# A change to a kernel

A Trainium2 kernel in raw Bass. Each change is traced through the code before it is run; then its result is given, and at the end why.

## The inputs

From the reference program:

~~~python
D_MODEL = 1024
BATCH = 1
SEQ = 512
DEPTH = 1
ATTN_WIDTH = D_MODEL // 2
ATTN_HEAD_DIM = 64
ATTN_QK_DIM = ATTN_HEAD_DIM // 2
ATTN_HEADS = ATTN_WIDTH // ATTN_HEAD_DIM
POOL_WIDTH = D_MODEL // 4
POOL_WINDOWS = (2, 4, 8, 16)
POOL_GROUPS = len(POOL_WINDOWS)
POOL_GROUP_DIM = POOL_WIDTH // POOL_GROUPS
CONV_WIDTH = D_MODEL // 4
CONV_GROUPS = 4
CONV_K = 3
MIX_WIDTH = ATTN_WIDTH + POOL_WIDTH + CONV_WIDTH
IN_WIDTH = 3 * ATTN_WIDTH + POOL_WIDTH + 3 * CONV_WIDTH
D_FF = ((8 * D_MODEL // 3 + 255) // 256) * 256
Q_BLOCK = 128
EPS = 1e-6
N_MEM = 256
BLOCK = 128
FOX_HEADS = 8
FOX_HD = 64
SWA_HEADS = 8
SWA_KV_HEADS = 2
SWA_HD = 64
WINDOW = 128
MEM_HEADS = 4
MEM_HD = 128
N_BRANCH = 3
PEER_HEADS = 8
N_KEYS = 128
N_EXPERTS = N_KEYS * N_KEYS
PEER_QD = 256
PEER_TOPK = 16
PEER_CHUNK = 128
NEG_INF = -1e30
FOX_W = FOX_HEADS * FOX_HD
SWA_W = SWA_HEADS * SWA_HD
SWA_KV_W = SWA_KV_HEADS * SWA_HD
MEM_W = MEM_HEADS * MEM_HD
_drawn_inputs = setup_inputs
def setup_inputs(seed=0):
    out = dict(first_inputs(seed))
    for name, value in second_inputs(seed + 1).items():
        if name != "x":
            out[name + "_2"] = value
    return out
def setup_inputs(seed=0):
    import zlib
    import numpy as np
    out = dict(_drawn_inputs(seed))
    spreads = {}
    factors = {'lambda_q1': 8.0,
     'lambda_k1': 8.0,
     'lambda_q2': 5.238,
     'lambda_k2': 8.0,
     'norm1_g_2': 5.862,
     'b_gate_2': 8.0,
     'fox_q_g_2': 8.0,
     'fox_k_g_2': 8.0,
     'swa_q_g_2': 8.0,
     'swa_k_g_2': 8.0,
     'swa_sinks_2': 37.2,
     'mem_norm_g_2': 8.0,
     'mem_q_g_2': 8.0,
     'mem_k_g_2': 8.0,
     'norm2_g_2': 40.035}
    for name, (base, spread) in spreads.items():
        noise = np.random.default_rng([zlib.crc32(name.encode()), seed]).standard_normal(out[name].shape)
        drawn = base * np.exp(spread * noise) if base else spread * noise
        out[name] = jnp.asarray(drawn.astype(out[name].dtype))
    for name, factor in factors.items():
        out[name] = (out[name] * factor).astype(out[name].dtype)
    return out
~~~

## The kernel

This version passes the check below. Parts that the changes do not touch are left out, as marked.

~~~python
from contextlib import ExitStack
import concourse.bass as bass
from concourse import mybir
P = 128
T = 512
QT = T // P
D = 1024
KD = D // P
DFF = 2816
FT = DFF // P
FFN_GROUPS = (8, 8, 6)
# ... lines 12 to 17 stand in the diff
TOPK = 16
CANDS = TOPK + 7 * 8 + 8
EPS = 1e-6
NEG_INF = -1e30
LAMBDA_INIT = 0.2
SLAB = 2048
PARTS = 4
PART = SLAB // PARTS
N_ADA = 6 * D // 256
ADA_FIRST = 8
ADA_LATER_AT = 10
# ... lines 29 to 38 left out
U_AT = HEADS + U_PICKS
# ... lines 40 to 59 left out
N_COLS = 0
# ... lines 61 to 72 left out
class Taken:
# ... lines 74 to 76 left out
    def take(self, sem, k=1):
        self.count[sem.name] = self.count.get(sem.name, 0) + k
        self.eng.wait_ge(sem, self.count[sem.name])
def build(nc, x_in, stream, cols_in, tables_in, mem_in, keys_in, u_rows, v_rows, out):
    g_dram = nc.dram_tensor("gates_dram", [GB, P, KEYS, GT], F32, kind="Internal").ap()
    gelu_dram = nc.dram_tensor("gelu_dram", [PAIRS, P, 2, TD], F32, kind="Internal").ap()
    with ExitStack() as ctx:
        def sb(name, shape, dt=F32):
            return ctx.enter_context(nc.sbuf_tensor(name, shape, dt))
        def sem(name):
            return ctx.enter_context(nc.semaphore(name))
        X = sb("X", [P, KD, T])
        with nc.sbuf_tensor("A_plain", [P, KD, T], F32) as A_plain:
            pass
        A_hi = sb("A_hi", [P, KD, T], F32R)
        with nc.sbuf_tensor("A_lo_plain", [P, KD, T], F32) as A_lo_plain:
            pass
        A_lo = sb("A_lo", [P, KD, T], F32R)
        with nc.sbuf_tensor("B_plain", [P, KD, T], F32) as B_plain:
            pass
        B_hi = sb("B_hi", [P, KD, T], F32R)
        with nc.sbuf_tensor("B_lo_plain", [P, KD, T], F32) as B_lo_plain:
            pass
        B_lo = sb("B_lo", [P, KD, T], F32R)
        raw = sb("raw", [P, 2, SLAB])
        with nc.sbuf_tensor("W_plain", [P, 4, SLAB], F32) as W_plain:
# ... lines 103 to 105 left out
        tab = sb("tab", [P, 512])
        ident_r = sb("ident_r", [P, P], F32R)
        col = sb("col", [P, N_COLS])
        wf_hi = sb("wf_hi", [P, KD, HEADS], F32R)
# ... lines 110 to 119 stand in the diff
            size = 1
            for n in shape:
                size *= n
            v = arena[:, start:start + size]
            if len(shape) == 2:
                v = v.rearrange("p (a b) -> p a b", b=shape[1])
            if len(shape) == 3:
                v = v.rearrange("p (a b c) -> p a b c", b=shape[1], c=shape[2])
            return v
        ident, mean_all, mean_64, mean_128 = (tab[:, i * P:(i + 1) * P] for i in range(4))
        def c_(name, i=0, n=1):
            a = COL_AT[name][0] + i
            return col[:, a:a + n]
        S = [at(512 * i, 512) for i in range(8)]
        Qt, Kt = at(4096, 4, T), at(6144, 4, T)
        V = at(8192, QT, 512)
        Ot = at(10240, 4, T)
# ... lines 137 to 141 left out
        c_row = at(15396, 1024)
# ... lines 143 to 185 left out
        v_first = (N_ADA + N_MID + PAIRS) % 2
        v_hi = [W_hi[:, v_first, :], W_hi[:, 1 - v_first, :], *(B_hi[:, 4 * i:4 * i + 4, :].rearrange("p a b -> p (a b)")
                                                                for i in range(2))]
        v_lo = [W_lo[:, v_first, :], W_lo[:, 1 - v_first, :], *(B_lo[:, 4 * i:4 * i + 4, :].rearrange("p a b -> p (a b)")
# ... lines 190 to 196 stand in the diff
        slab_half, v_half = sem("slab_half"), sem("v_half")
        slab_split = sem("slab_split")
        slab_used = sem("slab_used")
        const_loaded, table_loaded = sem("const_loaded"), sem("table_loaded")
        lin_ready = [sem(f"lin_ready{i}") for i in range(4)]
        lin_free = [sem(f"lin_free{i}") for i in range(4)]
        work_ready = [sem(f"work_ready{i}") for i in range(2)]
        work_free = [sem(f"work_free{i}") for i in range(2)]
# ... lines 205 to 207 left out
        act_step, dve_step = sem("act_step"), sem("dve_step")
        lo_ready = sem("lo_ready")
        gate_ready = sem("gate_ready")
        c_loaded, c_ready = sem("c_loaded"), sem("c_ready")
        square_ready = sem("square_ready")
# ... lines 213 to 218 stand in the diff
        hi_ready = sem("hi_ready")
        exp_ready = sem("exp_ready")
        p_ready = sem("p_ready")
        values_used = sem("values_used")
        diff_ready = sem("diff_ready")
        small_ready, small_done = sem("small_ready"), sem("small_done")
# ... lines 225 to 239 left out
        NORMS = {
# ... lines 241 to 247 left out
        HEAD_NORMS = {
# ... lines 249 to 281 left out
        def p_place(kind, u, p, turn0):
            return S[2 + u % 2] if kind == "diff" and p == 0 else bank[6 + (turn0 + u) % 2][:, :]
        L_SLOTS = {_kind: [S[0], S[1]] for _kind in BRANCHES}
        L_SLOTS["diff"] = [S[0], S[1], at(12288, 512), at(12800, 512)]
        recip_counts = at(512 * 6, 1024)
# ... lines 287 to 308 stand in the diff
                load_slab(ADA_FIRST + s, s % 2)
            for s in range(ADA_FIRST, N_ADA + 2):
# ... lines 311 to 317 stand in the diff
                for j in range(2):
                    sp.wait_ge(slab_split, s + (j - 1 - N_ADA))
                    sp.dma_start(raw[:, j, :], stream[s + j, :, :]).then_inc(slab_loaded[j], 16)
            for s in range(base - tail, base):
                sp.wait_ge(slab_split, s - 1 - N_ADA)
                sp.dma_start(raw[:, s % 2, :], stream[s, :, :]).then_inc(slab_loaded[s % 2], 16)
            def value_slab(s, j):
                slot = (base + j) % 2
                sp.wait_ge(slab_split, s + (j + base - N_ADA - 1))
                sp.dma_start(raw[:, slot, :], stream[s + (base + j), :, :]).then_inc(slab_loaded[slot], 16)
            def two_pairs(s, d):
                if s + d:
                    if s:
                        sp.wait_ge(act_ready, s + 2 * d - 2)
                else:
                    for j in range(2):
                        sp.wait_ge(g_stored[j], 8 * STORES * GB)
                for j in range(2):
                    sp.wait_ge(gelu_stored[j], s * 8 + (16 * d + 16))
# ... lines 337 to 351 left out
            for n, q in enumerate((QT - 1, *range(QT - 1))):
                sp.wait_ge(x_done, 2 * n + 2)
                sp.dma_start(out[P * q:P * q + P, :], y_tok[:, q, :]).then_inc(stored, 16)
            sp.wait_ge(stored, 16 * QT)
        @block.gpsimd
        def _(pool):
            def low_of(s):
                pool.tensor_tensor(W_lo[:, s % 2, :], raw[:, s % 2, :], W_hi[:, s % 2, :].bitcast(F32), ALU.subtract)\
# ... lines 360 to 371 stand in the diff
                def high(part):
                    cols = slice(PART * part, PART * part + PART)
                    pool.tensor_copy(W_hi[:, j, cols], raw[:, j, cols]).then_inc(slab_half, 1)
                def low(part):
                    cols = slice(PART * part, PART * part + PART)
                    pool.wait_ge(slab_half, s * PARTS + (PARTS * j + part + 1))
                    return pool.tensor_tensor(W_lo[:, j, cols], raw[:, j, cols], W_hi[:, j, cols].bitcast(F32),
                                              ALU.subtract)
                pool.tensor_tensor(beat[:, :], zero[:, :], zero[:, :], ALU.add)
                high(0)
                for part in range(1, PARTS):
                    high(part)
                    low(part - 1)
                low(PARTS - 1).then_inc(slab_split, 1)
            pool.memset(zero[:, :], 0.0).then_inc(zero_ready, 1)
            pool.wait_ge(zero_ready, 1)
# ... lines 388 to 397 stand in the diff
                for j in range(2):
                    split(s, j)
# ... lines 400 to 429 left out
        def _(pe):
            take = Taken(pe).take
            at_ = {"slab": 0, "lin": 0, "work": 0, "turn": 0, "values": 0}
            ready_in = [0, 0, 0, 0]
            mm = pe.matmul
# ... lines 435 to 448 left out
                tile_signal.append((slab_used, at_["slab"]))
                last.then_inc(slab_used, 1)
            def work():
                n = at_["work"]
                at_["work"] += 1
                if n >= 2:
                    pe.wait_ge(work_free[n % 2], n // 2)
                return n % 2
# ... lines 457 to 462 left out
            def slab():
# ... lines 464 to 479 left out
            def features_on_partitions(which, n_slabs, kts=KD, n=T, beside=iter(())):
                for _ in range(n_slabs):
                    slot = slab()
                    for m in range(2):
                        b = lin()
                        last = product(bank[b][:, 0:n], [(w_tile(slot, 256 * k + P * m), act_tile(which, k, 0, n))
# ... lines 486 to 496 stand in the diff
                        lh, ll = w_tile(slots[i // per_slab], stride * k + P * (i % per_slab))
                        rh, rl = act_tile(which, k)
                        mm(bank[b][:, :], lh, rh, start=k == ks[0], stop=False, skip_group_check=True)
                        mm(bank[b][:, :], lh, rl, start=False, stop=False, skip_group_check=True)
                        last = mm(bank[b][:, :], ll, rh, start=False, stop=k == ks[-1], skip_group_check=True)
                        if k == ks[-1]:
                            if i % per_slab < per_slab - 1:
                                lin_done(last, b)
                            else:
                                tile_signal.append((slab_used, at_["slab"] - n_slabs + 1 + i // per_slab))
                                last.then_inc(slab_used, 1)
            def tokens_on_partitions(which, n_slabs, blocks, first=0, width=256, beside=iter(())):
                for _ in range(n_slabs):
                    if width == 256:
                        slot = slab()
                    else:
                        slot = (N_ADA + at_["slab"] - 1) % 2
                    for q in range(blocks):
                        b = lin()
                        last = product(bank[b][:, 0:width], [(act_tile(which, k, P * q, P),
# ... lines 517 to 531 stand in the diff
                    b = work()
                    mm(bank[4 + b][:, 0:n], mean, S[g % 2][:, 0:n], start=True, stop=True).then_inc(work_ready[b], 1)
                g = 0
                for name in names:
                    tiles, n, mean, _ = HEAD_NORMS[name]
                    for _ in tiles:
                        yield mean_of(g, mean, n)
                        g += 1
            def attention(kind):
# ... lines 541 to 545 left out
                def scores(u):
                    h, q = us[u]
                    if kind == "fox" and q == 0:
                        b = work()
                        mm(bank[4 + b][:, :], ident[0:HEADS, h:h + 1].to_broadcast([HEADS, P]), c_heads,
                           start=True, stop=True, skip_group_check=True).then_inc(work_ready[b], 1)
                    for p in range(a["parts"]):
                        b = work()
                        w = P * (a["k1"](q) - a["k0"](q))
                        if kind == "diff":
                            rows = slice(64 * (h % 2) + 32 * p, 64 * (h % 2) + 32 * p + 32)
                            queries, keys_ = act_tile("B", h // 2, P * q, P), act_tile("A", h // 2)
                            product(bank[4 + b][:, :], [([x[rows, :] for x in queries], [x[rows, :] for x in keys_])])\
                                .then_inc(work_ready[b], 1)
                            continue
                        last = mm(bank[4 + b][:, 0:w], a["q"](h, p)[:, P * q:P * q + P],
                                  a["k"](h, p)[:, P * a["k0"](q):P * a["k1"](q)], start=True, stop=kind != "fox",
                                  skip_group_check=True)
                        if kind == "fox":
                            last = mm(bank[4 + b][:, w - P:w], ident, causal, start=False, stop=True,
                                      skip_group_check=True)
                        last.then_inc(work_ready[b], 1)
# ... lines 568 to 615 left out
                for u in range(len(us) + 3):
# ... lines 617 to 620 left out
                    if 2 <= u <= len(us) + 1:
                        turns(u - 2)
                    if u >= 3:
# ... lines 624 to 629 stand in the diff
            features_on_partitions("A", 4)
            pe.wait_ge(diff_ready, 1)
            for g in range(2):
                b = work()
                for r in range(2):
                    last = mm(bank[4 + b][64 * r:64 * r + 64, :], c_("w_pool", 64 * g, 64)[64 * r:64 * r + 64, :],
                              S[g][64 * r:64 * r + 64, :], start=True, stop=True, skip_group_check=True)
                last.then_inc(work_ready[b], 1)
            tokens_on_partitions("A", 2, QT)
# ... lines 639 to 647 stand in the diff
            stage()
            for n, g in enumerate(FFN_GROUPS):
                if n == 0:
                    behind_split("A")
# ... lines 652 to 663 left out
            for br in BRANCHES:
# ... lines 665 to 673 left out
                elif br == "swa":
                    beside = head_norm("swa_q", "swa_k")
                    features_on_partitions("A", 1, beside=beside)
                    slot = slab()
                    b = lin()
                    lin_done(product(bank[b][:, :], [(w_tile(slot, 256 * k), act_tile("A", k))
                                                     for k in range(KD)]), b)
# ... lines 681 to 688 stand in the diff
                    tokens_on_partitions("B", 2, MEM // P, beside=beside)
                stage()
                attention(br)
                behind_split("B", ks=range(4), n_slabs=1, stride=512)
# ... lines 693 to 697 left out
                    last = product(bank[b][:, :], [(w_tile(slot, 512 * k + P * m), act_tile("B", k))
                                                   for k in range(4)])
# ... lines 700 to 761 left out
            first = U_AT
# ... lines 763 to 783 left out
            for q in (QT - 1, *range(QT - 1)):
                for m in range(KD):
                    last = mm(two_banks[q][:, P * m:P * m + P], X[:, m, P * q:P * q + P], ident, start=m % 4 == 0, stop=False,
                              skip_group_check=True)
# ... lines 788 to 817 left out
        def _(act):
            take = Taken(act).take
            at_ = {"tile": 0, "work": 0, "turn": 0, "values": 0, "probs": 0}
            own = [0]
            def step(ins):
                own[0] += 1
                ins.then_inc(act_step, 1)
                act.wait_ge(act_step, own[0])
            def stage_end():
                act.drain().then_inc(act_stage, 1)
                take(dve_stage)
# ... lines 829 to 844 left out
            def root(n, to):
                w = at_["work"]
                at_["work"] += 1
                act.wait_ge(work_ready[w % 2], w // 2 + 1)
                act.activation(to[:, 0:n], bank[4 + w % 2][:, 0:n], ACT.Sqrt, bias=small[:, 0:1])\
                    .then_inc(work_free[w % 2], 1)
            def squares(name, ready=None):
                src, n, _, _, _ = NORMS[name]
                step(act.activation(small[:, 40:41], small[:, 0:1], ACT.Sqrt))
                for k in range(KD):
                    if ready:
                        ready(k)
                    if k >= 4:
                        take(square_summed)
                    act.activation(S[k % 4][:, 0:n], src[:, k, :], ACT.Square).then_inc(norm_square, 1)
# ... lines 860 to 863 left out
            def norm(name):
                src, n, _, shift, to = NORMS[name]
# ... lines 866 to 872 stand in the diff
                        take(whole_ready)
                        act.activation(A_hi[:, k, :], bank[6 + k % 2][:, :], ACT.Identity, bias=shift(k))\
                            .then_inc(hi_ready, 1)
                elif to:
                    split(KD, lambda k: bank[6 + k % 2][:, 0:n], to, n=n)
            def split(tiles, source, to, first=0, n=T):
                for k in range(tiles):
                    take(whole_ready)
                    act.activation((A_hi if to == "A" else B_hi)[:, first + k, 0:n], source(k), ACT.Copy)\
                        .then_inc(hi_ready, 1)
            def head_norm(*names, copied=()):
                tiles = [(t, HEAD_NORMS[name][1]) for name in names for t in HEAD_NORMS[name][0]]
                for i in range(len(tiles) + 1):
                    if i < len(tiles):
                        t, n = tiles[i]
                        if copied:
                            act.wait_ge(lin_free[copied[i] % 4], copied[i] // 4 + 1)
                        act.activation(S[i % 2][:, 0:n], t, ACT.Square).then_inc(square_ready, 1)
                    if i >= 1:
                        if i >= 3:
                            take(normed)
                        root(tiles[i - 1][1], S[2 + (i - 1) % 2])
                    if i == len(tiles):
                        for _ in range(min(2, len(tiles))):
                            take(normed)
                    yield
            def attention(kind):
# ... lines 900 to 906 left out
                for u in range(len(us) + 3):
                    if u < len(us):
                        h, q = us[u]
                        w = P * (a["k1"](q) - a["k0"](q))
                        for p in range(a["parts"]):
                            n = w0 + u * a["parts"] + p + (h + 1 if kind == "fox" else 0)
                            act.wait_ge(work_free[n % 2], n // 2 + 1)
# ... lines 914 to 916 left out
                            if kind == "swa":
                                act.activation(small[:, 32 + i % 4:33 + i % 4], c_("sinks", h), ACT.Exp,
                                               bias=small[:, 24 + i % 2:25 + i % 2])
                            places = len(L_SLOTS[kind])
                            act.activation(p_place(kind, u, p, turn0)[:, 0:w], L_SLOTS[kind][i % places][:, 0:w],
                                           ACT.Exp, scale=-1.0, bias=small[:, 24 + i % places:25 + i % places],
                                           accum_out=small[:, 28 + i % 4:29 + i % 4]).then_inc(exp_ready, 1)
# ... lines 924 to 940 left out
                    if kind == "diff" and u % 2 and u < len(us):
                        modulation(ADA_FIRST + u // 2)
                at_["values"] += len(us)
# ... lines 944 to 974 stand in the diff
                copy_to(pool_in[:, i, 8:8 + T])
            for i in range(2):
# ... lines 977 to 989 left out
            for c in range(2):
                for q in range(QT):
                    copy_to(V[:, q, 256 * c:256 * c + 256], width=256)
                if c == 0:
# ... lines 994 to 1006 stand in the diff
            stage_end()
            norm("ffn")
            stage_end()
            for g in FFN_GROUPS:
                for i in range(g):
# ... lines 1012 to 1014 left out
                    act.activation(B_hi[:, i, :], S[2 + i % 2], ACT.Copy).then_inc(hi_ready, 1)
# ... lines 1016 to 1027 left out
            for n_br, br in enumerate(BRANCHES):
# ... lines 1029 to 1042 left out
                if br == "fox":
# ... lines 1044 to 1046 left out
                    act.activation(forget_ln, forget_exp, ACT.Ln, bias=small[0:HEADS, 1:2]).then_inc(small_done, 1)
# ... lines 1048 to 1144 left out
            act.drain().then_inc(g_copied, 8)
# ... lines 1146 to 1152 left out
            first = U_AT
            for q, (with_tokens, between) in enumerate(U_BLOCKS):
# ... lines 1155 to 1171 left out
                for s in range(between):
                    for part in range(STORES // 2 * s, STORES // 2 * (s + 1) if s < 2 else 0):
                        store_gates(q, part)
                    gelus(first + with_tokens + s)
                first += with_tokens + between
            act.wait_ge(u_dotted, SLOTS)
# ... lines 1178 to 1184 stand in the diff
            def operand(p):
                act.wait_ge(act_ready, p + 1)
                if p >= 4:
# ... lines 1188 to 1205 left out
        def _(dve):
            take = Taken(dve).take
            at_ = {"tile": 0, "work": 0, "turn": 0, "exp": 0, "normed": 0}
            own = [0]
            def step(ins):
                own[0] += 1
                ins.then_inc(dve_step, 1)
                dve.wait_ge(dve_step, own[0])
            def stage_end():
                dve.drain().then_inc(dve_stage, 1)
                take(act_stage)
# ... lines 1217 to 1223 left out
            def work():
                w = at_["work"]
                at_["work"] += 1
                dve.wait_ge(work_ready[w % 2], w // 2 + 1)
                return w % 2, w // 2 + 1
            def root_inverse(n, to):
                w = at_["work"]
                at_["work"] += 1
                dve.wait_ge(work_free[w % 2], w // 2 + 1)
                step(dve.reciprocal(to[:, 0:n], to[:, 0:n]))
            def rest(k, source, to, first, n=T, followed=True):
                take(hi_ready)
                hi, lo = (A_hi, A_lo) if to == "A" else (B_hi, B_lo)
                ins = dve.tensor_tensor(lo[:, first + k, 0:n], source, hi[:, first + k, 0:n].bitcast(F32), ALU.subtract)
                if followed:
                    ins.then_inc(lo_ready, 1)
                    take(lo_ready)
                else:
                    step(ins)
            def norm(name, before=None):
                src, n, gain, shift, to = NORMS[name]
                w = at_["work"]
                at_["work"] += 1
# ... lines 1247 to 1255 stand in the diff
                                                 op0=ALU.mult, op1=ALU.mult).then_inc(whole_ready, 1)
                    elif k < KD:
                        dve.scalar_tensor_tensor(out=src[:, k, :], in0=src[:, k, :], scalar=gain(k), in1=root,
                                                 op0=ALU.mult, op1=ALU.mult).then_inc(x_normed, 1)
                    if to and k >= 1:
                        y = bank[6 + (k - 1) % 2][:, 0:n]
                        take(hi_ready)
                        if shift:
                            ins = dve.scalar_tensor_tensor(out=lo[:, k - 1, 0:n], in0=y, scalar=shift(k - 1),
                                                           in1=hi[:, k - 1, 0:n].bitcast(F32),
                                                           op0=ALU.add, op1=ALU.subtract)
                        else:
                            ins = dve.tensor_tensor(lo[:, k - 1, 0:n], y, hi[:, k - 1, 0:n].bitcast(F32), ALU.subtract)
                        if name == "mem":
                            step(ins)
                        else:
                            ins.then_inc(lo_ready, 1)
                            take(lo_ready)
                dve.drain().then_inc(work_free[w % 2], 1)
            def split(tiles, source, to, first=0, followed=True):
                for k in range(tiles):
                    rest(k, source(k), to, first, followed=followed)
            def head_norm(*names):
                tiles = [(t, HEAD_NORMS[name][1], HEAD_NORMS[name][3](i))
                         for name in names for i, t in enumerate(HEAD_NORMS[name][0])]
                for i, (t, n, gain) in enumerate(tiles):
                    r = S[2 + i % 2]
                    root_inverse(n, r)
                    dve.scalar_tensor_tensor(out=t, in0=t, scalar=gain, in1=r[:, 0:n], op0=ALU.mult, op1=ALU.mult)\
                        .then_inc(normed, 1)
                at_["normed"] += len(tiles)
                dve.wait_ge(normed, at_["normed"])
            def attention(kind):
# ... lines 1289 to 1292 left out
                def logits(u):
# ... lines 1294 to 1296 left out
                    if q == 0 and kind == "fox":
                        b, n = work()
                        dve.tensor_copy(ck[:, h % 2, :], bank[4 + b][:, :]).then_inc(work_free[b], 1)
# ... lines 1300 to 1303 left out
                    for p in range(a["parts"]):
# ... lines 1305 to 1311 left out
                        first, times = 3.0e38, -1.0
                        if kind == "diff":
                            bias, times = dist[:, 384 - P * q:384 - P * q + T], 2.0 ** -(h + 1)
                        elif kind == "fox":
                            bias, times = ck[:, h % 2, 0:w], 1.0
                        elif kind == "swa":
                            bias, first = swa_bias[:, h % 2, 256 - w:256], small[:, 48 + h:49 + h]
                        else:
                            bias = zero[:, :].to_broadcast([P, w])
                        dve.tensor_tensor_reduce(L, bias, s, times, first, ALU.add, ALU.min, top)\
                            .then_inc(work_free[b], 1)
                        i += 1
                def normalise(u):
# ... lines 1325 to 1332 left out
                    sums = small[:, 28 + j % 4:28 + j % 4 + parts]
# ... lines 1334 to 1338 left out
                    if kind == "diff":
                        p1 = p_place(kind, u, 1, n0)
                        step(dve.tensor_scalar(p1, p1, inv[:, 1:2], small[:, 6:7], ALU.mult, ALU.mult))
                        dve.scalar_tensor_tensor(out=S[4 + u % 2], in0=p0, scalar=inv[:, 0:1], in1=p1,
                                                 op0=ALU.mult, op1=ALU.add).then_inc(p_ready, 1)
                    else:
                        dve.tensor_scalar(S[4 + u % 2][:, 0:w], p0[:, 0:w], inv, None, ALU.mult).then_inc(p_ready, 1)
# ... lines 1346 to 1353 left out
            step(dve.memset(small[:, :], 0.0))
            dve.memset(small[:, 0:1], EPS)
            dve.memset(small[:, 1:2], 1.0)
# ... lines 1357 to 1372 stand in the diff
                step(dve.tensor_tensor(S[5][:, 32 * i:32 * i + 32], lam[:, 64 * i:64 * i + 32],
                                       lam[:, 64 * i + 32:64 * i + 64], ALU.mult))
            dve.tensor_reduce(small[:, 2:4], S[5][:, 0:64].rearrange("p (i n) -> p i n", i=2), AX, ALU.add)\
                .then_inc(small_ready, 1)
            dve.tensor_scalar(small[:, 8:12], c_("g_subln", 0, 4), 1.0 - LAMBDA_INIT, None, ALU.mult)
            dve.tensor_scalar(small[:, 16:17], c_("g_fox_q"), -(HD ** -0.5), None, ALU.mult)
# ... lines 1379 to 1403 stand in the diff
                dve.memset(conv_in[:, i, 0:1], 0.0)
                dve.memset(conv_in[:, i, 1 + T:2 + T], 0.0)
# ... lines 1406 to 1414 left out
            step(dve.drain())
            for i in range(2):
# ... lines 1417 to 1423 left out
                dve.tensor_tensor(y, y, b_gate_t[:, i, :], ALU.mult).then_inc(whole_ready, 1)
# ... lines 1425 to 1439 left out
            dve.drain().then_inc(diff_ready, 1)
            for g in range(2):
                b, n = work()
                dve.tensor_scalar(S[2 + g], bank[4 + b][:, :], c_("pool_scale", g), None, ALU.mult)\
                    .then_inc(work_free[b], 1)
                dve.wait_ge(work_free[b], n)
# ... lines 1446 to 1451 stand in the diff
            n = 2 * ADA_FIRST
# ... lines 1453 to 1462 stand in the diff
                    if gate is None:
                        tile(lambda b: dve.tensor_tensor(X[:, m, :], b[:, :], X[:, m, :], ALU.add))
                    else:
# ... lines 1466 to 1472 left out
            for g in FFN_GROUPS:
                for i in range(g):
# ... lines 1475 to 1479 left out
                    dve.drain().then_inc(whole_ready, 1)
# ... lines 1481 to 1488 left out
            for br in BRANCHES:
                skip(4)
                if br == "fox":
# ... lines 1492 to 1494 left out
                    dve.scalar_tensor_tensor(out=forget_abs, in0=forget, scalar=-1.0, in1=forget,
                                             op0=ALU.mult, op1=ALU.min).then_inc(small_ready, 1)
# ... lines 1497 to 1552 left out
            for h in range(HEADS):
                skip(2)
                for q in range(QT):
                    b, n = work()
                    c = cand[:, q % 2, :]
                    first, second = (top_v[:, q, h, TOPK * i:TOPK * i + TOPK] for i in range(2))
# ... lines 1559 to 1690 left out
    slabs = []
    def columns(w, first=0, last=None):
        for a in range(first, w.shape[1] if last is None else last, 256):
            slabs.append(_slab(w[:, a:a + 256]))
    ada = i["w_ada"][0].T.reshape(N_ADA, 2, P, D).transpose(0, 2, 1, 3).reshape(N_ADA, P, SLAB)
# ... lines 1696 to 1747 left out
        "b_ada": tiles(i["b_ada"]), "g_mix": tiles(i["g_mix"]), "g_subln": tiles(i["g_subln"]),
# ... lines 1749 to 1795 left out
~~~

## The check

Each version is built for the chip and then run in the instruction-level simulator with its race detector on. The run must end, and the outputs must be finite and agree with the reference within bounds. A version can fail by a data race, a semaphore race, a deadlock, NaN or inf, wrong values, a read of memory that it has not written, or a refusal by the build. The simulator fills memory that was never written with NaN and refuses most reads of bytes that still belong to an earlier tile.

## Change 1, to the kernel above

~~~diff
--- before.py
+++ after.py
@@ -12,6 +12,7 @@
 HEADS = 8
 HD = 64
 BUSY = 3
+HEAD_BUSY = 4
 MEM = 256
 MEM_HEADS = 4
 KEYS = 128
@@ -110,10 +111,11 @@
         wf_lo = sb("wf_lo", [P, KD, HEADS], F32R)
         mod = sb("mod", [P, 48])
         gs = sb("gs", [P, 2, KD])
-        small = sb("small", [P, 56])
+        small = sb("small", [P, 88])
         zero = sb("zero", [P, 1])
         beat = sb("beat", [P, 1])
         arena = sb("arena", [P, ARENA])
+        roots = small[:, 56:88]
         two_banks = [ctx.enter_context(nc.psum_tensor(f"banks{2 * i}", [P, 1024], F32)) for i in range(4)]
         bank = [two_banks[i // 2][:, 512 * (i % 2):512 * (i % 2) + 512] for i in range(8)]
         def at(start, *shape):
@@ -190,7 +192,7 @@
                                                                 for i in range(2))]
         y_tok = X.rearrange("p (q a) b -> p q (a b)", q=QT)
         slab_loaded = [sem("slab_loaded0"), sem("slab_loaded1")]
-        ada_loaded = [sem(f"ada_loaded{i}") for i in range(4)]
+        ada_loaded = [sem(f"ada_loaded{i}") for i in range(ADA_FIRST)]
         ada_used = sem("ada_used")
         ada_times_c = sem("ada_times_c")
         zero_ready = sem("zero_ready")
@@ -213,6 +215,7 @@
         norm_square = sem("norm_square")
         square_summed = sem("square_summed")
         root_ready = sem("root_ready")
+        root_inverted, root_spread = sem("root_inverted"), sem("root_spread")
         x_normed = sem("x_normed")
         normed = sem("normed")
         whole_ready = sem("whole_ready")
@@ -287,22 +290,23 @@
         def ada_rows(slab):
             return slab.rearrange("p (m i) -> p m i", m=2)
         c_rows = c_row.unsqueeze(1).to_broadcast([P, 2, D])
-        def ada_place(s):
-            return W_plain[:, s - 2, :] if 2 <= s < 6 else raw[:, s % 2, :]
+        ada_places = [at(4096 + SLAB * i, SLAB) for i in range(4)] + \
+            [t[:, 4 * i:4 * i + 4, :].rearrange("p a b -> p (a b)") for t in (B_plain, B_lo_plain) for i in range(2)]
+        c_psum = two_banks[0][:, :]
         tile_signal = []
+        def head_root(b, i):
+            return bank[(6, 7, 5 - b, 4 + b)[i]]
         @block.sync
         def _(sp):
             base = N_ADA + N_MID + PAIRS
             sp.dma_start(c_row, cols_in[:, N_COLS:N_COLS + D]).then_inc(c_loaded, 16)
-            for s in range(2):
-                sp.dma_start(raw[:, s, :], stream[s, :, :]).then_inc(slab_loaded[s], 16)
-            sp.dma_start(X[:, :, :], x_in.rearrange("(k p) t -> p k t", p=P)).then_inc(const_loaded, 16)
-            for s in range(4):
-                sp.dma_start(W_plain[:, s, :], stream[2 + s, :, :]).then_inc(ada_loaded[s], 16)
+            for s in range(ADA_FIRST):
+                sp.dma_start(ada_places[s], stream[s, :, :]).then_inc(ada_loaded[s], 16)
+                if s == 0:
+                    sp.dma_start(X[:, :, :], x_in.rearrange("(k p) t -> p k t", p=P)).then_inc(const_loaded, 16)
             def load_slab(n, place):
                 sp.dma_start(raw[:, place, :], stream[n, :, :]).then_inc(slab_loaded[place], 16)
-            for s in range(6, ADA_FIRST + 2):
-                sp.wait_ge(ada_used, s - 5 if s < ADA_FIRST else s - 1)
+            for s in range(ADA_FIRST, ADA_FIRST + 2):
                 load_slab(s, s % 2)
             for s in range(2, ADA_LATER_AT):
                 sp.wait_ge(slab_split, s - 1)
@@ -311,7 +315,7 @@
                 if s < ADA_FIRST + 2:
                     sp.wait_ge(slab_split, ADA_LATER_AT - 1 + s - ADA_FIRST)
                 else:
-                    sp.wait_ge(ada_used, s - 1)
+                    sp.wait_ge(ada_used, s - 1 - ADA_FIRST)
                 load_slab(ADA_LATER_AT + s, s % 2)
             tail = (base - N_ADA) % 2
             with sp.Fori(N_ADA + ADA_LATER_AT + 2, base - tail - 1, 2) as s:
@@ -360,12 +364,12 @@
                     .then_inc(slab_split, 1)
             def split_whole(s):
                 j = s % 2
-                pool.wait_ge(slab_loaded[j], (s - j) * 8 + (8 * (N_ADA - 4) + 16))
+                pool.wait_ge(slab_loaded[j], (s - j) * 8 + (8 * (N_ADA - ADA_FIRST) + 16))
                 pool.wait_ge(slab_used, s - 1)
                 pool.tensor_copy(W_hi[:, j, :], raw[:, j, :]).then_inc(slab_half, 1)
                 pool.wait_ge(slab_half, s + (IN_PARTS * (PARTS - 1) + 1))
                 low_of(s)
-            def split(s, j, ada=N_ADA - 4):
+            def split(s, j, ada=N_ADA - ADA_FIRST):
                 pool.wait_ge(slab_loaded[j], s * 8 + (8 * ada + 16))
                 if not isinstance(s, int) or s >= 2:
                     pool.wait_ge(slab_used, s + (j - 1))
@@ -388,10 +392,10 @@
             n = N_MID + 2 * PAIRS
             for s in range(0, ADA_LATER_AT, 2):
                 for j in range(2):
-                    split(s, j, ADA_FIRST - 4)
+                    split(s, j, 0)
             pool.wait_ge(c_ready, 2)
             for s in range(ADA_FIRST, N_ADA):
-                pool.wait_ge(slab_loaded[s % 2], 8 * (s - s % 2 + ADA_LATER_AT - 4) + 16)
+                pool.wait_ge(slab_loaded[s % 2], 8 * (s - s % 2 + ADA_LATER_AT - ADA_FIRST) + 16)
                 w = ada_rows(raw[:, s % 2, :])
                 pool.tensor_tensor(w, w, c_rows, ALU.mult).then_inc(ada_times_c, 1)
             with pool.Fori(ADA_LATER_AT, IN_PARTS - 1, 2) as s:
@@ -486,11 +490,13 @@
                                                          for k in range(kts)])
                         lin_done(last, b) if m == 0 else slab_done(last)
                         next(beside, None)
-            def behind_split(which, ks=range(KD), waits=range(KD), n_slabs=1, stride=256):
+            def behind_split(which, ks=range(KD), waits=range(KD), n_slabs=1, stride=256, ahead=None):
                 slots = [slab() for _ in range(n_slabs)]
                 per_slab = stride // P
                 banks = [lin() for _ in range(n_slabs * per_slab)]
                 for k in ks:
+                    if ahead and k == waits[0]:
+                        ahead()
                     if k in waits:
                         take(lo_ready)
                     for i, b in enumerate(banks):
@@ -517,15 +523,26 @@
                                                               w_tile(slot, 256 * k + first, width)) for k in range(KD)])
                         lin_done(last, b) if q < blocks - 1 else slab_done(last)
                         next(beside, None)
-            def norm(name):
-                n = NORMS[name][1]
+            def norm_sums(name):
+                blocks = NORMS[name][1] // P
                 b = work()
                 for k in range(KD):
                     take(norm_square)
-                    last = mm(bank[4 + b][:, 0:n], mean_all, S[k % 4][:, 0:n], start=k == 0, stop=k == KD - 1)
+                    for q in range(blocks):
+                        last = mm(bank[4 + b][:, q:q + 1], S[k % 4][:, P * q:P * q + P], mean_all[:, 0:1],
+                                  start=k == 0 and q == 0, stop=k == KD - 1, skip_group_check=True)
                     if k < 4:
                         last.then_inc(square_summed, 1)
                 last.then_inc(work_ready[b], 1)
+                return b, blocks
+            def norm_spread(b, blocks):
+                take(root_inverted)
+                for q in range(blocks):
+                    last = mm(bank[4 + b][:, P * q:P * q + P], roots[:, q:q + 1].to_broadcast([P, P]), ident,
+                              start=q == 0, stop=True, skip_group_check=True)
+                last.then_inc(root_spread, 1)
+            def norm(name):
+                norm_spread(*norm_sums(name))
             def head_norm(*names):
                 def mean_of(g, mean, n):
                     take(square_ready)
@@ -624,6 +641,8 @@
                         values(u - 3)
             take(const_loaded, 16 * 3)
             norm("first")
+            for _ in range(HEAD_BUSY):
+                mm(bank[2][:, :], mean_all, tab[:, :], start=True, stop=True, skip_group_check=True)
             behind_split("A")
             stage()
             features_on_partitions("A", 3)
@@ -639,9 +658,24 @@
             stage()
             attention("diff")
             stage()
-            for _ in head_norm("subln"):
-                pass
-            behind_split("B", ks=(4, 5, 6, 7, 0, 1, 2, 3), waits=range(4))
+            b = work()
+            for i in range(4):
+                take(square_ready)
+                for q in range(QT):
+                    last = mm(bank[4 + b][:, 8 * i + 2 * q:8 * i + 2 * q + 2], S[i][:, P * q:P * q + P], mean_64[:, 0:P:HD],
+                              start=i == 0 and q == 0, stop=True, skip_group_check=True)
+            last.then_inc(work_ready[b], 1)
+            def spread_heads():
+                take(root_inverted)
+                for i in range(4):
+                    for q in range(QT):
+                        for r in range(2):
+                            at_head = 8 * i + 2 * q + r
+                            last = mm(head_root(b, i)[HD * r:HD * r + HD, P * q:P * q + P],
+                                      roots[:, at_head:at_head + 1].to_broadcast([P, HD]), ident,
+                                      start=q == 0, stop=True, skip_group_check=True)
+                    last.then_inc(root_spread, 1)
+            behind_split("B", ks=(4, 5, 6, 7, 0, 1, 2, 3), waits=range(4), ahead=spread_heads)
             stage()
             features_on_partitions("B", 3)
             norm("ffn")
@@ -681,8 +715,9 @@
                     next(beside)
                     tokens_on_partitions("A", 1, QT, first=P, width=P, beside=beside)
                 else:
-                    norm("mem")
+                    sums = norm_sums("mem")
                     features_on_partitions("A", 1)
+                    norm_spread(*sums)
                     stage()
                     beside = head_norm("mem_q", "mem_k")
                     features_on_partitions("B", 2, n=MEM, beside=beside)
@@ -866,7 +901,7 @@
                 w = at_["work"]
                 at_["work"] += 1
                 act.wait_ge(work_ready[w % 2], w // 2 + 1)
-                act.activation(bank[4 + w % 2][:, 0:n], bank[4 + w % 2][:, 0:n], ACT.Sqrt, bias=small[:, 0:1])\
+                act.activation(roots[:, 0:n // P], bank[4 + w % 2][:, 0:n // P], ACT.Sqrt, bias=small[:, 0:1])\
                     .then_inc(root_ready, 1)
                 if to and shift:
                     for k in range(KD):
@@ -944,31 +979,25 @@
                 at_["probs"] += len(us)
                 at_["work"] += len(us) * a["parts"] + (HEADS if kind == "fox" else 0)
             def modulation(s):
-                act.wait_ge(ada_times_c, s + 1)
+                act.wait_ge(ada_times_c, s + 1 - ADA_FIRST)
                 for m in range(2):
-                    w = (ada_place(s) if s < ADA_FIRST else raw[:, s % 2, :])[:, D * m:D * m + D]
+                    w = raw[:, s % 2, D * m:D * m + D]
                     ins = act.activation(w, w, ACT.Copy, accum_out=mod[:, 2 * s + m:2 * s + m + 1])
                 ins.then_inc(ada_used, 1)
             def silu_of_c(n):
                 if n > 1:
                     act.dma_start(c_row, cols_in[:, N_COLS:N_COLS + D]).then_inc(c_loaded, 16)
                 act.wait_ge(c_loaded, 16 * n)
-                act.activation(c_row, c_row, ACT.Silu).then_inc(c_ready, 1)
+                act.activation(c_psum if n == 1 else c_row, c_row, ACT.Silu).then_inc(c_ready, 1)
             act.dma_start(col[:, :], cols_in[:, 0:N_COLS]).then_inc(const_loaded, 16)
             act.dma_start(tab[:, :], tables_in[:, 0:512]).then_inc(const_loaded, 16)
             silu_of_c(1)
-            for s in range(2):
-                modulation(s)
             act.wait_ge(const_loaded, 16 * 3)
-            take(small_ready)
-            act.activation(small[:, 4:6], small[:, 2:4], ACT.Exp).then_inc(small_done, 1)
+            squares("first")
+            norm("first")
+            stage_end()
             act.activation(wf_hi[:, :, :], c_("w_forget", 0, 64).rearrange("p (k h) -> p k h", k=KD), ACT.Copy)\
                 .then_inc(small_done, 1)
-            squares("first")
-            for s in range(2, ADA_FIRST):
-                modulation(s)
-            norm("first")
-            stage_end()
             load(dist, "distance")
             load(recip_counts, "pool_recip")
             for i in range(2):
@@ -994,13 +1023,19 @@
                     split(2, lambda i: S[2 + i], "B", first=4)
             for i in range(4):
                 act.activation(A_hi[:, i, :], Kt[:, i, :], ACT.Copy).then_inc(hi_ready, 1)
+            take(small_ready)
+            act.activation(small[:, 4:6], small[:, 2:4], ACT.Exp).then_inc(small_done, 1)
             loaded()
             stage_end()
             silu_of_c(2)
             attention("diff")
             stage_end()
-            for _ in head_norm("subln"):
-                pass
+            for i in range(4):
+                act.activation(S[i], Ot[:, i, :], ACT.Square).then_inc(square_ready, 1)
+            w = at_["work"]
+            at_["work"] += 1
+            act.wait_ge(work_ready[w % 2], w // 2 + 1)
+            act.activation(roots, bank[4 + w % 2][:, 0:32], ACT.Sqrt, bias=small[:, 0:1]).then_inc(root_ready, 1)
             split(4, lambda i: Ot[:, i, :], "B")
             stage_end()
             squares("ffn", after_residual())
@@ -1178,7 +1213,7 @@
             act.activation(dots, dots, ACT.Gelu).then_inc(dots_gelu, 1)
             def high(p):
                 slab = p + N_MID + PAIRS
-                act.wait_ge(slab_loaded[slab % 2], 8 * (slab - slab % 2 + N_ADA - 4) + 16)
+                act.wait_ge(slab_loaded[slab % 2], 8 * (slab - slab % 2 + N_ADA - ADA_FIRST) + 16)
                 if p >= 4:
                     act.wait_ge(slab_used, slab - 3)
                 act.activation(v_hi[p % 4], raw[:, slab % 2, :], ACT.Copy).then_inc(v_half, 1)
@@ -1247,9 +1282,10 @@
                 root = bank[4 + w % 2][:, 0:n]
                 hi, lo = (A_hi, A_lo) if to == "A" else (B_hi, B_lo)
                 take(root_ready)
-                step(dve.reciprocal(root, root))
+                dve.reciprocal(roots[:, 0:n // P], roots[:, 0:n // P]).then_inc(root_inverted, 1)
                 if before:
                     before()
+                take(root_spread)
                 for k in range(KD + 1):
                     if k < KD and to:
                         dve.scalar_tensor_tensor(out=bank[6 + k % 2][:, 0:n], in0=src[:, k, :], scalar=gain(k), in1=root,
@@ -1357,16 +1393,15 @@
             for h in range(HEADS):
                 rows = slice(64 * (h % 2), 64 * (h % 2) + 64)
                 dve.memset(small[rows, 12 + h // 2:13 + h // 2], -(2.0 ** (h + 1)) * 32 ** -0.5)
-            def ada_product(s):
-                if 2 <= s < 6:
-                    dve.wait_ge(ada_loaded[s - 2], 16)
-                else:
-                    dve.wait_ge(slab_loaded[s % 2], 16 if s < 2 else 32)
-                w = ada_rows(ada_place(s))
-                dve.tensor_tensor(w, w, c_rows, ALU.mult).then_inc(ada_times_c, 1)
+            def first_modulations(*slabs):
+                for s in slabs:
+                    dve.wait_ge(ada_loaded[s], 16)
+                    for m in range(2):
+                        w = ada_places[s][:, D * m:D * m + D]
+                        dve.scalar_tensor_tensor(out=w, in0=w, scalar=1.0, in1=c_psum, op0=ALU.mult, op1=ALU.mult,
+                                                 accum_out=mod[:, 2 * s + m:2 * s + m + 1])
             dve.wait_ge(c_ready, 1)
-            for s in range(2):
-                ada_product(s)
+            first_modulations(0)
             take(const_loaded, 16 * 3)
             lam = c_("lambda", 0, 128)
             for i in range(2):
@@ -1379,25 +1414,26 @@
             dve.tensor_scalar(small[:, 48:56], c_("sinks", 0, 8), -1.0, None, ALU.mult)
             dve.tensor_scalar(small[:, 17:18], c_("g_swa_q"), HD ** -0.5, None, ALU.mult)
             dve.tensor_scalar(small[:, 18:19], c_("g_mem_q"), P ** -0.5, None, ALU.mult)
-            take(small_done, 2)
-            step(dve.tensor_tensor(small[:, 7:8], small[:, 5:6], small[:, 4:5], ALU.subtract))
-            dve.tensor_scalar(small[:, 6:7], small[:, 7:8], -LAMBDA_INIT, None, ALU.add)
+            biases = bank[3][:, 0:56]
+            dve.tensor_copy(biases, col[:, 0:56])
             dve.tensor_copy(ident_r[:, :], ident)
-            dve.tensor_tensor(wf_lo[:, :, :], c_("w_forget", 0, 64).rearrange("p (k h) -> p k h", k=KD),
-                              wf_hi[:, :, :].bitcast(F32), ALU.subtract)
             def gain(i, g):
                 a = 8 + 24 * i
                 return dve.scalar_tensor_tensor(out=gs[:, i, :], in0=mod[:, a:a + 8], scalar=1.0, in1=c_(g, 0, 8),
                                                 op0=ALU.add, op1=ALU.mult)
-            for s in range(2, ADA_FIRST):
-                ada_product(s)
+            first_modulations(*range(1, ADA_FIRST - 1))
             def first_modulation():
-                take(ada_used, ADA_FIRST)
+                first_modulations(ADA_FIRST - 1)
+                step(dve.drain())
                 n = 2 * ADA_FIRST
-                step(dve.tensor_tensor(mod[:, 0:n], mod[:, 0:n], c_("b_ada", 0, n), ALU.add))
-                step(gain(0, "g_mix"))
+                step(dve.tensor_tensor(mod[:, 0:n], mod[:, 0:n], biases[:, 0:n], ALU.add))
+                step(dve.scalar_tensor_tensor(out=gs[:, 0, :], in0=mod[:, 8:16], scalar=1.0, in1=biases[:, 48:56],
+                                              op0=ALU.add, op1=ALU.mult))
             norm("first", first_modulation)
             stage_end()
+            take(small_done)
+            dve.tensor_tensor(wf_lo[:, :, :], c_("w_forget", 0, 64).rearrange("p (k h) -> p k h", k=KD),
+                              wf_hi[:, :, :].bitcast(F32), ALU.subtract)
             for i in range(2):
                 dve.memset(pool_in[:, i, 0:8], 0.0)
                 dve.memset(pool_in[:, i, 8 + T:16 + T], 0.0)
@@ -1446,6 +1482,9 @@
                 dve.drain().then_inc(whole_ready, 1)
             split(2, lambda i: S[2 + i], "B", first=4, followed=False)
             split(4, lambda i: Kt[:, i, :], "A", followed=False)
+            take(small_done)
+            step(dve.tensor_tensor(small[:, 7:8], small[:, 5:6], small[:, 4:5], ALU.subtract))
+            dve.tensor_scalar(small[:, 6:7], small[:, 7:8], -LAMBDA_INIT, None, ALU.add)
             stage_end()
             attention("diff")
             take(ada_used, N_ADA - ADA_FIRST)
@@ -1453,10 +1492,19 @@
             step(dve.tensor_tensor(mod[:, n:48], mod[:, n:48], c_("b_ada", n, 48 - n), ALU.add))
             gain(1, "g_ffn")
             stage_end()
-            head_norm("subln")
-            for i in range(4):
-                dve.drain().then_inc(whole_ready, 1)
-            split(4, lambda i: Ot[:, i, :], "B")
+            w = at_["work"]
+            at_["work"] += 1
+            take(root_ready)
+            dve.reciprocal(roots, roots).then_inc(root_inverted, 1)
+            for i in range(5):
+                if i < 4:
+                    take(root_spread)
+                    o = Ot[:, i, :]
+                    dve.scalar_tensor_tensor(out=o, in0=o, scalar=small[:, 8 + i:9 + i], in1=head_root(w % 2, i)[:, :],
+                                             op0=ALU.mult, op1=ALU.mult).then_inc(whole_ready, 1)
+                if i >= 1:
+                    rest(i - 1, Ot[:, i - 1, :], "B", 0)
+            dve.drain().then_inc(work_free[w % 2], 1)
             stage_end()
             def residual(gate=None):
                 for m in range(KD):
~~~

### Trace

1. The hunks in order.
   - `HEAD_BUSY = 4` is added.
   - `small` goes from 56 to 88 columns, with `roots = small[:, 56:88]`.
   - `ada_loaded` has eight semaphores, and `root_inverted` and `root_spread` are new.
   - `ada_places` are four arena slabs (4096 to 12288) and four halves of `B_plain`/`B_lo_plain`. `c_psum` is banks 0 and 1, and `head_root` picks among banks 4 to 7.
   - SP loads eight ada slabs into those places with no wait, and X after the first.
   - Pool's `slab_loaded` and SP's `ada_used` thresholds are rebased.
   - PE: `behind_split` gains `ahead`. `norm` becomes `norm_sums` plus `norm_spread`, four busy matmuls go to bank 2, and the subln norm is rewritten.
   - ACT: the root goes to `roots`, silu goes to `c_psum`, and the start-up and subln parts are reordered.
   - DVE: `first_modulations` replaces `ada_product`, `biases` is in bank 3, the small_done work moves, and subln is rewritten.

2. Slab counts. `N_ADA` is 24 and `ADA_FIRST` is 8. The `raw` slots formerly received two slabs each before slab 8 (0 and 6, 1 and 7), which is the old subtraction of 4 pairs. Now the first load into `raw` is `load_slab(8, 0)`. `split(0, 0, 0)` waits for 16, the first increment. For s = 8 the Pool ada product waits for 8*(8 + 10 - 8) + 16 = 96. Slot 0 receives five slabs from the first ten and then this one, which is 6*16 = 96. `modulation(8)` waits for `ada_times_c` 1, and only Pool increments that now. The counts agree.

3. Norm arithmetic. `norm_sums` multiplies `S[k % 4][:, P*q:...]` as stationary by `mean_all[:, 0:1]`, giving token q*128+p on partition p in column q. Only k = 0, q = 0 starts. The Trainium skill's PSUM page says that this clears the whole bank's bits, so columns 1 to 3 overwrite at k = 0 and add from k = 1 to 7. `norm_spread` computes `roots[:, q]` broadcast, transposed, times `ident`, which gives out[m, n] = roots[n, q]. It runs after `root_inverted`, and DVE takes `root_spread` before reading. The ACT read of the sums precedes `root_ready`, so PE's rewrite of that bank is ordered through DVE.

4. `c_psum` and `biases`. ACT writes banks 0 and 1 and then increments `c_ready`; DVE waits for it. DVE copies `col[:, 0:56]` into bank 3 after `take(const_loaded, 16 * 3)`. Does PE touch banks 0, 1 or 3 meanwhile? The busy matmuls use bank 2. `behind_split("A")` starts with `take(lo_ready)`, which DVE raises only after `first_modulation`. PE stays out. The placement of `g_mix` at columns 48 to 56 rests on left-out lines. Each DVE instruction has one PSUM tensor input.

5. `mod` read after write. Seven slabs' accumulations, then slab 7, then `step(dve.drain())`, then `mod[:, 0:16]` is read. The drain with its wait orders accumulators and `biases` alike.

6. Start-up on ACT: what did the removed lines order? Formerly ACT ran `modulation(0)` and `modulation(1)` (waiting on `ada_times_c`, incremented by DVE), then `take(small_ready)`, and only then `squares("first")`. Now the order is: two DMA issues, `silu_of_c(1)`, `act.wait_ge(const_loaded, 16 * 3)`, `squares("first")`. The first line of `squares` is `step(act.activation(small[:, 40:41], small[:, 0:1], ACT.Sqrt))`. It reads column 0 of `small` and writes column 40.

7. Who writes those columns? DVE does: `step(dve.memset(small[:, :], 0.0))`, then `dve.memset(small[:, 0:1], EPS)`. The first covers columns 0 to 87, so column 40 and the new `roots` too. Is any wait on ACT before `squares` met by DVE? `c_loaded` is incremented by the SP DMA of `c_row`, which SP issues first with no wait. `const_loaded` reaches 48 from three DMAs: X from SP, behind only DMA issues, and `col` and `tab` from ACT. None depends on DVE. `step` on DVE increments `dve_step`, which only DVE waits on in the printed lines.

8. Does another engine bring the order in? PE waits on `const_loaded` and then `norm_square`, which ACT raises after that activation. Pool's `zero_ready` concerns another tensor. `c_ready` runs from ACT to DVE and comes after the memsets in DVE's program, so it gives DVE no reason to be finished before ACT reads. The first increment from DVE that ACT now takes is `whole_ready` in `norm("first")`, after the root. So ACT's read of `small[:, 0:1]`, its write of `small[:, 40:41]`, its later bias read and its write of `roots[:, 0:4]` all lie unordered against the DVE memsets. The engines synchronise only through semaphores, as the skill's architecture page states. In time the DMA wait probably lets the memsets land first, so NaN is unlikely, but nothing orders the accesses.

9. Moved waits. ACT increments `small_done` for `wf_hi` and then for the exp; DVE takes 1 before `wf_lo` and 1 before `small[:, 7:8]`, in the same order. `take(small_ready)` now stands just before the exp, far after `squares`, so it cannot close step 8.

10. Subln. PE puts 4*4*2 = 32 columns in bank 4+b, with only the first starting. ACT takes roots of 32, DVE inverts them, and PE spreads column 8i+2q+r into rows 64r to 64r+63. For q = 0 both r start, but in different quadrants, so neither clears the other. Place i = 3 reuses the sums' bank after ACT has read it. DVE waits on `root_spread` for each i, and `rest(i - 1)` follows `hi_ready`. ACT's `split` takes `whole_ready` four times against four increments. No cycle appears, since `ahead` runs before the first `lo_ready` wait, at k = 0 after 4 to 7.

11. Weighing. The counts, banks and arithmetic traced hold. The one fault found is the lost DVE-to-ACT order on `small`, formerly carried by `take(small_ready)` and `ada_times_c`. It lies at the start of the run and does not depend on the schedule for a detector that goes by semaphores. The forecast is a data race, reported at ACT's first use of `small`. The remaining doubt is the left-out lines.

Verdict before the run: it fails with a data race (chance of passing: 10 in 100).

### Result

The version failed with a data race.

~~~text
RaceCondition: Single-core race (core 0)
READ(small) without proper synchronization with prior op WRITE(small) which is DVE instruction #1, but this READ is only synchronized with DVE instructions through #0.
Prior Instruction I-14895 : DVE Memset out=[dt.float32@small_set:[[88, 128], [1, 88]]] mode=Const constant=0  update:S[dve_step]++1
Current Instruction I-11994 : ACT Activation wait:S[const_loaded]>=48 out=[dt.float32@small_set+40:[[88, 128], [1, 1]]] in=[dt.float32@small_set:[[88, 128], [1, 1]], 0, 1, 0] func=ActivationFunctionType.Sqrt  update:S[act_step]++1
~~~

## Trying a fix

Step 8 found this: DVE instruction #1 is `dve.memset(small[:, :], 0.0)`, and I-11994 is the Sqrt in `squares("first")`, waiting only on `const_loaded` 48. A repair needs an increment on the EPS memset, taken by ACT first; restoring `take(small_ready)` there would needlessly wait for the lambda reduction.

~~~diff
--- before.py
+++ after.py
@@ -217,4 +217,5 @@
         root_ready = sem("root_ready")
         root_inverted, root_spread = sem("root_inverted"), sem("root_spread")
+        eps_ready = sem("eps_ready")
         x_normed = sem("x_normed")
         normed = sem("normed")
@@ -994,4 +995,5 @@
             silu_of_c(1)
             act.wait_ge(const_loaded, 16 * 3)
+            take(eps_ready)
             squares("first")
             norm("first")
@@ -1389,5 +1391,5 @@
                 skip(a["heads"] if kind == "diff" else a["heads"] + KD)
             step(dve.memset(small[:, :], 0.0))
-            dve.memset(small[:, 0:1], EPS)
+            dve.memset(small[:, 0:1], EPS).then_inc(eps_ready, 1)
             dve.memset(small[:, 1:2], 1.0)
             for h in range(HEADS):
~~~

The whole-tile memset is stepped before the EPS memset, so `eps_ready` covers columns 0, 40 and `roots` for ACT. DVE waits for nothing from ACT before these memsets, so no cycle arises. Existing counts stay as they are; one semaphore is added. The first fault may have hidden another in the moved start-up work, the spread roots or the subln banks, partly resting on left-out lines. That is the main doubt. Chance of passing: 77 in 100.

The patched version passed the check.

The pass confirms that `eps_ready` closes the race on `small`, though the patched version was not run on a chip. The patch cures the fault: ACT waits for the EPS memset before its first read. It gives up only the overlap of those memsets with `squares("first")`. Another place is `take(small_ready)` before `squares`. That DVE waits for nothing from ACT before the memsets partly rests on left-out lines 1346 to 1353.

## Why change 1 failed

In the first kernel `squares("first")` was covered by `modulation(0)` and `modulation(1)`, which waited on DVE's `ada_times_c`, and by `take(small_ready)`, whose increment follows the memsets in DVE's program.

The rule that decides the case is in the skill's architecture page: engines synchronise only through semaphores, and unsynchronised access to one memory is a real hazard. A chip lacks the order too; whether the DMA wait would hide it is not run.

The trace in hindsight. Steps 6 to 8 decided it.

Step 2 is false in "the old subtraction of 4 pairs". It was 4 slabs: slabs 2 to 5 went to `W_plain`, so each `raw` slot held two of its four, two fewer per slot. The new thresholds it counts, 16 and 96, stand.

Step 4's place for `g_mix` rested on left-out lines.

The pass of the patched version settles, in the simulator, the doubts over the rebased counts, the spread norms and the subln banks.

To carry over. When start-up work is reordered and a wait such as `take(small_ready)` moves down with the code it visibly served, check every earlier use of that buffer on the same engine, including tiny reads such as a bias or warm-up column, for another semaphore path from the engine that initialises it.
